# A change to a kernel

A Trainium2 kernel in raw Bass. Each change is traced through the code before it is run; then its result is given, and at the end why.

## The inputs

From the reference program:

~~~python
D_MODEL = 1024
BATCH = 1
SEQ = 512
DEPTH = 2
N_MEM = 256
N_MIXERS = 2
N_A = (DEPTH + 1) // 2
N_B = DEPTH // 2
MIX_WIDTH = D_MODEL
MEM_HEADS = 4
MEM_HEAD_DIM = MIX_WIDTH // 4 // MEM_HEADS
MEM_WIDTH = MEM_HEADS * MEM_HEAD_DIM
MIXER_WIDTH = MIX_WIDTH - MEM_WIDTH
GLA_HEADS = 4
GLA_DV = MIXER_WIDTH // GLA_HEADS
GLA_DK = GLA_DV // 2
GLA_HK = GLA_HEADS * GLA_DK
GLA_GATE_RANK = 16
GLA_GATE_TAU = 16.0
GLA_CHUNK = 64
GLA_IN = 2 * GLA_HK + MIXER_WIDTH + GLA_GATE_RANK + MEM_WIDTH + MIX_WIDTH
DIL_GROUPS = ((128, 1), (512, 4), (2048, 16))
DIL_HEADS = 6
DIL_HEAD_DIM = MIXER_WIDTH // DIL_HEADS
DIL_IN = len(DIL_GROUPS) * 3 * MIXER_WIDTH + MEM_WIDTH + MIX_WIDTH
ROPE_THETA = 500000.0
ROPE_DIM = DIL_HEAD_DIM // 4
NORM_EPS = 1e-6
CTX_LEN = 256
GRID_W = 64
HG_WIDTH = D_MODEL // 2
HG_DIM = 128
HG_HEADS = HG_WIDTH // HG_DIM
CHUNK = 64
DA_WIDTH = D_MODEL // 4
DA_HEADS = 4
DA_V = DA_WIDTH // DA_HEADS
DA_QK = DA_V // 2
Q_BLOCK = 128
FT_GROUPS = 4
def setup_inputs(seed=0):
    out = dict(first_inputs(seed))
    for name, value in second_inputs(seed + 1).items():
        if name != "x":
            out[name + "_2"] = value
    return out
def setup_inputs(seed=0):
    import zlib
    import numpy as np
    out = dict(_drawn_inputs(seed))
    spreads = {}
    factors = {'mem_norm_w': 8.0,
     'norm_w': 2.813,
     'b_gate': 2.694,
     'gla_norm_w': 5.505,
     'norm_g_2': 3.02,
     'hg_lb_logits_2': 8.0,
     'hg_onorm_2': 8.0,
     'da_subln_2': 8.0}
    for name, (base, spread) in spreads.items():
        noise = np.random.default_rng([zlib.crc32(name.encode()), seed]).standard_normal(out[name].shape)
        drawn = base * np.exp(spread * noise) if base else spread * noise
        out[name] = __import__('jax').numpy.asarray(drawn.astype(out[name].dtype))
    for name, factor in factors.items():
        out[name] = (out[name] * factor).astype(out[name].dtype)
    return out
~~~

## The kernel

This version passes the check below. Parts that the changes do not touch are left out, as marked.

~~~python
# ... lines 1 to 4 stand in the diff
import concourse.bass as bass
from concourse import mybir
F32 = mybir.dt.float32
F32R = mybir.dt.float32r
BF16 = mybir.dt.bfloat16
U16 = mybir.dt.uint16
ALU = mybir.AluOpType
ACT = mybir.ActivationFunctionType
AX = mybir.AxisListType.X
# ... lines 14 to 38 left out
        lo, hi = CW[name]
# ... lines 40 to 90 left out
        self.steps, self.count = [], Counter()
    def add(self, kind, *key):
        self.count[kind] += 1
        self.steps.append((kind, self.count[kind], key))
        return self.count[kind]
class Ring:
    def __init__(self, *aps):
        self.aps, self.until, self.busy, self.i = list(aps), [() for _ in aps], [False] * len(aps), 0
    def full(self):
        return all(self.busy)
    def take(self):
        assert not self.full()
        while self.busy[self.i % len(self.aps)]:
            self.i += 1
        j = self.i % len(self.aps)
        self.i += 1
        self.busy[j] = True
        return j, self.aps[j], self.until[j]
    def done(self, j, *points):
        self.until[j], self.busy[j] = points, False
# ... lines 111 to 113 left out
    def wait_ge(self, name, value):
        if self.met.get(name, 0) < value:
            self.met[name] = value
            self.o.wait_ge(self.sems(name), value)
    def wait_all(self, points):
        for name, value in points:
            self.wait_ge(name, value)
# ... lines 121 to 124 left out
    def activation(self, out, in_, func, **kw):
        need = ACT_SET.get(func)
        if need is not None and need != self.loaded:
            self.o.preload_act_table_set(need)
            self.loaded = need
        return self.o.activation(out, in_, func, **kw)
def interleave(jobs, width):
    live, jobs = [], list(jobs)
    while live or jobs:
        while jobs and len(live) < width:
            live.append(jobs.pop(0))
        for j in list(live):
            if next(j, "end") == "end":
                live.remove(j)
def together(lead, follow, rate, start=0):
    for _ in range(start):
        next(follow, None)
    due = 0
    for _ in lead:
        due += rate
        while due >= 1:
            due -= 1
            next(follow, None)
    for _ in follow:
        pass
class Chunk:
    def __init__(self, slot, view, ready, until, loads):
        self.slot, self.view, self.ready, self.until, self.loads = slot, view, ready, until, loads
class Proj:
    def __init__(self, out, pairs, need, until, copies, free):
        self.out, self.pairs, self.need, self.until, self.copies, self.free = out, pairs, need, until, copies, free
        self.n, self.done = 0, []
# ... lines 157 to 162 left out
        self.K, self.V, self.nt, self.q, self.dirs, self.v, self.outs, self.b = K, V, nt, q, dirs, v, outs, bufs
        self.pair, self.turn, self.prod, self.out, self.need, self.vneed = pair, turn, prod, out, need, vneed
        self.state, self.q_ready, self.steps, self.lv, self.am, self.slots = {}, {}, [], {}, {}, {}
        self.gate = None
        self.cum, self.kt, self.dec = {}, {}, {}
def build(nc, A, out, dump=None):
    with ExitStack() as ctx:
        made = {}
        def sem(name):
            if name not in made:
                made[name] = ctx.enter_context(nc.semaphore("s_" + name))
            return made[name]
        PS = ctx.enter_context(nc.psum_tensor("PS", [128, 8, 512], F32))[:, :, :]
        top = [-(-nc.sbuf_base // 32) * 32]
        def at(name, offset, cols, dt=F32):
# ... lines 178 to 185 left out
        MISC = sb("MISC", 128)
        STAT = sb("STAT", 64 * 8)
        X = sb("X", 4096)
        XC = sb("XC", 2048)
        HT = sb("HT", 8 * 768)
        WR = sb("WR", 2 * 4096)
        HNB = sb("HNB", 1024)
        EX = sb("EX", 4096)
        AR_AT = top[0]
        ARN = (nc.sbuf_usable_end - AR_AT) // 4
        AR = at("AR", AR_AT, ARN)
        XSP = nc.dram_tensor("x_spill", (128, 6144), F32, kind="Internal").ap()
        class Arena:
            def __init__(self, base=AR, size=ARN, at=0):
                self.at, self.base, self.size = at, base, size
            def get(self, cols):
                assert self.at + cols <= self.size, (self.at, cols, self.size)
                self.at += cols
                return self.base[:, self.at - cols:self.at]
# ... lines 205 to 212 left out
        MX = EX[:, 0:2048].rearrange("p (i n) -> p i n", i=2)
        hk = lambda k: HT3[:, k, :]
        xt = lambda i: X3[:, i, :] if i < 4 else XC3[:, i - 4, :]
        NBG, GNW, SUBC, LB = MISC[0:96, 0:4], MISC[:, 4:7], MISC[:, 7:9], MISC[:, 9:11]
# ... lines 217 to 228 left out
        def stat(base, size, n):
            j = 8 * (base + (n - 1) % size)
            return STAT[:, j:j + 8]
        bank = lambda b: PS[:, b, :]
        def banks(*ids):
            return Ring(*[bank(b) for b in ids])
        def pair(b):
            return PS[:, b:b + 2, :]
        P = Plan()
# ... lines 238 to 260 left out
        def proj(out_, pairs, chunk, need, until, copies, free=()):
# ... lines 262 to 278 left out
        def tok(act_k, i, chunk, c0, n, ring, need, dst, eng, scale=None, free=(), K=8):
# ... lines 280 to 284 left out
        def feat(act_k, lo, hi, chunk, c0, m, ring, need, dst, eng, scale=None, free=(), K=8):
# ... lines 286 to 317 left out
        ar = Arena()
# ... lines 319 to 321 left out
        ar = Arena()
# ... lines 323 to 326 left out
        th = norms([Norm(MX[:, i, :], [HT3], 128 * i, vec("mem_norm"), None, [("mem", 16)]) for i in range(2)])
# ... lines 328 to 383 left out
        def project_out(BRv, nb, tiles, gain, extra, wout, copy_to, need=None, after=None, taken=()):
# ... lines 385 to 422 left out
        def modulation(l, halves, mbank, tbank, halves_until=(), m_until=(), t_until=()):
            hring, mb, tb = Ring(*halves), Ring(bank(mbank)), Ring(bank(tbank))
            hring.until, mb.until, tb.until = [halves_until, halves_until], [m_until], [t_until]
            for c in range(12):
                w = load(A["w_mod_2"][l][:, 512 * c:512 * c + 512], 8, 512)
                jh, half, h_until = hring.take()
                j, m, until = mb.take()
                for p in proj(m[0:2, :], [(CV[:, k, :], w.view[:, k, :]) for k in range(8)], w, [], until,
                              [("d", half, m[0:2, :], None)], h_until):
                    yield
                mb.done(j, *p.done)
                yield
                j, t, until = tb.take()
                n = P.add("mod", l, c, half, t, until, p)
                hring.done(jh, ("mod_t", n))
                tb.done(j, ("mod_d", n))
        ar = Arena(at=first_base)
        BR1 = ar.get(4096).rearrange("p (i n) -> p i n", i=4)
        QM1 = ar.get(1024).rearrange("p (f n) -> p f n", f=2)
        qkf = ar.get(8 * 512).rearrange("p (f n) -> p f n", f=8)
        VG = ar.get(4 * 768).rearrange("p (i n) -> p i n", i=4)
        LGA = ar.get(4 * 512).rearrange("p (f n) -> p f n", f=4)
        at0 = ar.at
        GL = ar.get(512)
        WGU = ar.get(384)
# ... lines 448 to 460 stand in the diff
                jk, kh, kh_until = b["KH"].take()
                jt, kt, kt_until = b["KT"][d].take()
                js, sp, sp_until = b["SP"][d].take()
                jq, qh, qh_until = b["QH"][d].take()
                jd, dec, dec_until = b["DEC"][d].take()
                H.kt[d], H.dec[d] = kt, dec
                H.state[d] = dict(sp=sp[0:K, 0:nt * V].rearrange("p (i n) -> p i n", n=V), until=sp_until, at={})
                H.slots[d] = (jt, js, jq, jd)
                n = P.add("hp1", H, d, kh[0:K, 0:H.nt * 128], kh_until, dec, dec_until, qh[0:K, 0:nt * 128], qh_until)
                H.cum[d] = ("hp_c", n)
                yield
                n = P.add("hp2", H, d, kh[0:K, 0:128 * nt], qh[0:K, 0:128 * nt])
                H.q_ready[d] = (qh, ("hp_p", n))
                yield
                got = []
                for a in range(0, nt, 4):
                    e = min(nt, a + 4)
                    j, bk, until = H.turn.take()
                    m = P.add("hp3", H, d, a, e, kh, kt, bk, until, kt_until, ("hp_m", n))
                    H.turn.done(j, ("hp_v", m))
                    got.append(("hp_v", m))
                    yield
# ... lines 483 to 489 stand in the diff
                some = H.steps[g0:g0 + per]
                j, bk, until = H.turn.take()
                n = P.add("hp4", H, some, bk, until)
                yield
                for s_, (a, d) in enumerate(some):
                    order = H.dirs[d][3]
                    m = P.add("hp5", H, a, d, bk[0:K, V * s_:V * s_ + V], n)
                    H.state[d]["at"][order[a + 1]] = ("hp_u", m)
                    H.state[d]["last"] = ("hp_u", m)
# ... lines 499 to 506 stand in the diff
            for d in range(len(H.dirs)):
                j, xb, until = H.b["X"][d].take()
                n = P.add("hl1", H, i, d, xb, until)
                H.lv[i][d] = dict(j=j, xb=xb, exped=("hl_e", n))
        def levels_weigh(H, at_):
            i = H.outs[at_]
            for d in range(len(H.dirs)):
                n = P.add("hl2", H, i, d, H.lv[i][d])
                H.lv[i][d]["weighed"] = [("hl_p", n), ("hl_q", n)]
        def levels_multiply(H, i):
            for d in range(len(H.dirs)):
                L = H.lv[i][d]
# ... lines 519 to 522 left out
        def levels_reduce(H, i):
            H.am[i] = []
            for d in range(len(H.dirs)):
                if d:
                    yield
                L = H.lv[i][d]
                jm, M, m_until = H.b["M"].take()
# ... lines 530 to 540 left out
        def output_end(H, i, n, j, bk):
            m = P.add("hoe", H, i, bk, n)
# ... lines 543 to 548 stand in the diff
                if at_ + 1 < len(H.outs):
                    levels_begin(H, at_ + 1)
                yield
                late = i
# ... lines 553 to 558 left out
            n, j, bk = output(H, late)
            output_end(H, late, n, j, bk)
# ... lines 561 to 567 stand in the diff
        th = norms([Norm(X3[:, i, :], [HT3], 128 * i, vec("norm"), None, [("x", 16)]) for i in range(4)])
        r = banks(0, 1, 2, 3, 4, 5, 6, 7)
# ... lines 570 to 593 left out
        for h, H in enumerate(glas):
# ... lines 595 to 615 left out
        ar = Arena(at=first_base)
# ... lines 617 to 624 left out
        th = norms([Norm(X3[:, i, :], [HT3], 128 * i, vec("norm", 8), None, []) for i in range(4)])
# ... lines 626 to 632 left out
        tring = banks(5, 6)
        oring.until[0], tring.until[1] = r.until[1], r.until[0]
        SG, RT, SB, PTb = Ring(*SGs), Ring(*RTs), Ring(*SBs), Ring(*PTbs)
        sall, sall_until = PS[:, 0:3, :], [(("norm_m", 2 * P.count["norm2"]),)]
        lring.until[0] = sall_until[0]
# ... lines 638 to 667 left out
                    def late(sg=sg, jg=jg, n=n, s_=s_, i=i):
                        j, tb, until = tring.take()
                        eng = eng_of(i)
                        turn_counts["q" + eng] += 1
                        m = P.add("qturn", [sg[:, 128 * gg:128 * gg + 128] for gg in range(3)], tb, until, ("rope_d", n),
                                  QK[:, 3 * s_:3 * s_ + 3, 128 * i:128 * i + 128], eng, free)
                        SG.done(jg, ("qturn_p", m))
                        tring.done(j, ("qturn_" + eng, turn_counts["q" + eng]))
                        done.append(tring.until[j][0])
                    yield
            qk_done[h] = done
        class Att:
            pass
# ... lines 681 to 752 left out
        def scale_cols(ar, l, j, gc):
            cols = [ar.get(8) for _ in range(2)]
            for who in range(2):
                n = P.add("cols", cols[who], modcol(l, j, who), gc)
            return cols, ("cols", n)
        def add_normed(y, i, GV, need):
# ... lines 759 to 809 stand in the diff
            w2 = A["w_in_2"][l]
            gc = lambda j: gcol(l, j)
            ar = Arena()
            BR = ar.get(6 * 768).rearrange("p (i n) -> p i n", i=6)
            FTT = ar.get(2 * 768).rearrange("p (f n) -> p f n", f=2)
            base = ar.at
            cols, cneed = scale_cols(ar, l, 1, gc(0))
            th = norms([Norm(xt(i), [HT3], 128 * i, cols[i // 4], modcol(l, 0, i // 4), [cneed, *xneed]) for i in range(6)])
# ... lines 818 to 825 stand in the diff
                lring.until[b_] = (("norm_m", 2 * P.count["norm2"]),)
            w = load(w2[:, 2560:3072], 8, 512)
            for i in range(6):
# ... lines 829 to 836 left out
                j, tb, until = tring.take()
# ... lines 838 to 849 left out
            for who, (n, name, tiles0, off) in enumerate(((T, "k_dft", 0, 0), (TC, "k_dftc", 4, 512))):
# ... lines 851 to 863 left out
                for f in range(2):
                    j, bk, until = tring.take()
                    p = proj_now(bk[:, 0:n], [(cs64[:, 128 * c:128 * c + 128], PQ[:, c, f, 0:n]) for c in range(2)], None, ready, until,
                                 [(eng_of(f), FTT[:, f, off:off + n], bk[:, 0:n], None)])
# ... lines 868 to 875 stand in the diff
                    if b_:
                        return X[:, 768 * n:768 * n + 768] if n < 5 else XC[:, 768 * (n - 5):768 * (n - 4)]
# ... lines 878 to 898 stand in the diff
                w = load([(0, 128, w2[:, 128 * h:128 * h + 128]), (128, 128, w2[:, 1536 + 128 * h:1536 + 128 * h + 128]),
                          (256, 128, w2[:, 2048 + 128 * h:2048 + 128 * h + 128])], 8, 384)
# ... lines 901 to 923 left out
                w = load([(0, 128, w2[:, 512 + 128 * h:512 + 128 * h + 128]), (128, 128, w2[:, 1024 + 128 * h:1024 + 128 * h + 128])], 8, 256)
                yield
# ... lines 926 to 976 stand in the diff
            GV, gneed = residual_rows(ar, l, 2, gc(1))
            ON = vec("hg_onorm", l, 1)
# ... lines 979 to 990 left out
            TT = 128 * nt
# ... lines 992 to 995 left out
            HH = [k3(HR[:, 8 * TT * p_:8 * TT * (p_ + 1)], 8) for p_ in range(2)]
            xar = Arena(EX, 4096)
            cols, cneed = scale_cols(xar, l, 4, gc(2))
            tmps = [xar.get(512) for _ in range(2)]
            th = norms([Norm(xt(i), HH, 128 * i, cols[i // 4], modcol(l, 3, i // 4), [cneed]) for i in range(nt)], tmps)
# ... lines 1001 to 1098 left out
        def pe_program(e):
            mm = lambda o, l, r, start, stop: e.o.matmul(o, l, r, start=start, stop=stop, skip_group_check=True)
            def turn(bk, ins):
                for i, a in enumerate(ins):
                    m = e.o.transpose(bk[0:a.shape[1], 128 * i:128 * i + a.shape[0]], a, ident[0:a.shape[0], 0:a.shape[0]])
                return m
            def group(o, pairs):
                for i, (l, r) in enumerate(pairs):
                    m = mm(o, l, r, i == 0, i == len(pairs) - 1)
                return m
# ... lines 1109 to 1112 left out
                e.o.drain().then_inc(sem("fence"))
# ... lines 1114 to 1170 left out
            def hl3(n, H, i, d, L, until):
                k = H.dirs[d][0]
                x3 = L["xb"][0:H.K, :].rearrange("p (l n) -> p l n", l=7)
                sv = L["S"].rearrange("p b n -> p (b n)").rearrange("p (l n) -> p l n", l=8)
# ... lines 1175 to 1179 left out
            def ho(n, H, i, bk, until):
                e.wait_all(until)
                pairs = [(Am, H.v[i]) for _, Am, _ in H.am[i]]
                for _, _, ready in H.am[i]:
                    e.wait_ge(*ready)
                for d in range(len(H.dirs)):
                    if i in H.state[d]["at"]:
                        e.wait_ge(*H.state[d]["at"][i])
                        e.wait_ge(*H.q_ready[d][1])
                        pairs.append((H.q_ready[d][0][0:H.K, 128 * i:128 * i + 128], H.state[d]["sp"][:, i, :]))
                group(bk[:, 0:H.V], pairs).then_inc(sem("ho"))
            def qturn(n, ins, tb, until, ready, to, eng, free):
                e.wait_ge(*ready)
                e.wait_all(until)
                turn(tb, ins).then_inc(sem("qturn_p"))
# ... lines 1195 to 1200 left out
            def da_t(n, a, x, lo, hi, tb, until, eng):
                e.wait_ge("da_e", x)
                e.wait_all(until)
                turn(tb, [a.p[:, 128 * j:128 * j + 128] for j in range(lo, hi)]).then_inc(sem("da_t"))
            def da_o(n, a, x, groups, ob, until, to):
                e.wait_all(groups)
                e.wait_all(until)
                group(ob[:, 0:128], [(a.t[:, 128 * j:128 * j + 128], a.v[j]) for j in range(a.nk)]).then_inc(sem("da_o"))
            def rr(n, gv, cl, dg, c):
                b = (n - 1) % 2
                e.wait_ge("rr_a" if b else "rr_d", (n - 1) // 2)
# ... lines 1212 to 1233 stand in the diff
                    for sp_, (lo, hi) in enumerate(spans):
                        p = ubank[q_, sp_][1]
                        for kk in range(2):
                            k = 2 * c + kk
                            first = c == 0 and kk == 0 and not (sp_ == 1 and q_ % 2 == 1)
# ... lines 1239 to 1251 left out
            return dict(setup=setup, fence=fence, norm2=norm2, pj0=pj0, pj1=pj1, ma_s=ma_s, ma_t=ma_t, ma_o=ma_o, turn=turn_, mod=mod,
                        gl=gl, hp3=hp3, hp4=hp4, hl3=hl3, ho=ho, qturn=qturn, da_s=da_s, da_t=da_t, da_o=da_o, rr=rr, df_s=df_s,
                        df_t=df_t, df_o=df_o, up=up, dn=dn, dump=dumped(e))
        def act_program(e):
            def rstd(st, n, count, name, v):
                e.wait_ge(name, v)
                e.activation(st[:, n:2 * n], st[:, 0:n], ACT.Ln, scale=1.0 / count, bias=eps).then_inc(sem(name))
                e.wait_ge(name, v + 1)
                e.activation(st[:, n:2 * n], st[:, n:2 * n], ACT.Exp, scale=-0.5).then_inc(sem(name))
# ... lines 1261 to 1270 left out
                e.o.drain().then_inc(sem("fence"))
# ... lines 1272 to 1344 left out
            def qturn(n, ins, tb, until, ready, to, eng, free):
                if eng == "a":
# ... lines 1347 to 1349 left out
                    e.activation(to, tb[:, 0:128 * w].rearrange("p (g n) -> p g n", g=w), ACT.Copy).then_inc(sem("qturn_a"))
            def da_x(n, a):
# ... lines 1352 to 1354 left out
                e.activation(p, p, ACT.Exp, bias=st[:, 1:2], accum_out=st[:, 2:3]).then_inc(sem("da_e"))
            def da_t(n, a, x, lo, hi, tb, until, eng):
                if eng == "a":
                    e.wait_ge("da_t", n)
                    e.wait_all(a.t_until)
                    e.activation(a.t[:, 128 * lo:128 * hi], tb[:, 0:128 * (hi - lo)], ACT.Copy).then_inc(sem("da_ca"))
            def fnorm(n, i):
                st = stat(28, 4, n)
                e.activation(HNB, X3[:, i, :], ACT.Square, accum_out=st[:, 0:1]).then_inc(sem("fn_a"))
                rstd(st, 1, D, "fn_a", 3 * n - 2)
            def rr(n, gv, cl, dg, c):
                if n % 2 == 0:
                    e.wait_ge("rr_p", 4 * n)
                    e.activation(gv, bank(1), ACT.Copy).then_inc(sem("rr_a"))
            def an(n, y, x, gv, need):
                st = stat(32, 4, n)
                e.wait_all(need)
# ... lines 1372 to 1393 stand in the diff
                e.activation(kf, lg, ACT.Sigmoid, scale=-1.0).then_inc(sem("hg_s"))
                e.activation(lg, lg, ACT.Sigmoid).then_inc(sem("hg_s"))
            def hq(n, q, ready):
# ... lines 1397 to 1404 left out
            def cv(n, o, src, ready, until):
                e.wait_ge(*ready)
                e.wait_all(until)
                e.activation(o[:, 0], src, ACT.Copy).then_inc(sem("cv_a"))
# ... lines 1409 to 1414 left out
            def gt_end(n, late, a_until):
                hi, lo, v, m, _ = late
# ... lines 1417 to 1422 left out
        def dve_program(e):
            tt, ts, stt, copy = e.o.tensor_tensor, e.o.tensor_scalar, e.o.scalar_tensor_tensor, e.o.tensor_copy
# ... lines 1425 to 1468 left out
                e.o.drain().then_inc(sem("fence"))
# ... lines 1470 to 1653 left out
            def da_t(n, a, x, lo, hi, tb, until, eng):
# ... lines 1655 to 1662 left out
            def da_o(n, a, x, groups, ob, until, to):
                e.wait_ge("da_o", n)
                e.wait_ge("da_r", x)
                ts(to, ob[:, 0:128], stat(20, 8, x)[:, 3:4], None, ALU.mult).then_inc(sem("da_f"))
            def fnorm(n, i):
# ... lines 1668 to 1671 left out
            def rr_c(n, to, m, g):
                tt(to, m, g, ALU.mult).then_inc(sem("rr_c"))
            def rr(n, gv, cl, dg, c):
                e.wait_ge("rr_c", c)
                for k in range(4):
                    e.wait_ge("rr_p", 4 * (n - 1) + k - 1)
                    ts(dg[k % 2], ident, cl[:, k:k + 1], None, ALU.mult).then_inc(sem("rr_g"))
                if n % 2:
                    e.wait_ge("rr_p", 4 * n)
                    copy(gv, bank(0)).then_inc(sem("rr_d"))
            def cols(n, to, m, g):
                stt(to, m, 1.0, g, ALU.add, ALU.mult).then_inc(sem("cols"))
            def an(n, y, x, gv, need):
                st = stat(32, 4, n)
                e.wait_ge("an_a", 3 * n)
                e.wait_all(need)
# ... lines 1688 to 1717 stand in the diff
            def hg(n, lg, kf, low, onem, ready, free):
                e.wait_ge("hg_s", 2 * n - 1)
                ts(kf, kf, onem, None, ALU.mult).then_inc(sem("hg_k"))
                e.wait_ge("hg_s", 2 * n)
                ts(lg, lg, onem, low, ALU.mult, ALU.add).then_inc(sem("hg_u"))
                e.wait_ge("hg_u", n)
                ts(lg, lg, 1e-19, None, ALU.max).then_inc(sem("hg_l"))
            def cv(n, o, src, ready, until):
                e.wait_ge(*ready)
                e.wait_ge("cv_a", n)
                tt(o[:, 1], src, o[:, 0].bitcast(F32), ALU.subtract).then_inc(sem("cv_d"))
            def gt(n, v, pg, pu, up_n, until, late, a_until):
# ... lines 1730 to 1732 left out
                tt(v, v, pu, ALU.mult).then_inc(sem("gt_m"))
            def gt_end(n, late, a_until):
                hi, lo, v, m, _ = late
                e.wait_ge("gt_h", m)
                tt(lo, v, hi.bitcast(F32), ALU.subtract).then_inc(sem("gt_l"))
            def dn(n, o, ac, tk, bk, need, y, first, before):
                e.wait_ge("dn", n)
                if first:
                    copy(y, bk).then_inc(sem("dn_d"))
                else:
                    e.wait_ge("dn_d", before)
                    tt(y, y, bk, ALU.add).then_inc(sem("dn_d"))
            return dict(setup=setup, fence=fence, norm1=norm1, norm2=norm2, pj1=pj1, ma_x=ma_x, ma_t=ma_t, ma_f=ma_f, ga=ga, turn=turn_, mod=mod,
                        gl=gl, hp1=hp1, hp2=hp2, hp5=hp5, hl1=hl1, hl2=hl2, hl4=hl4, hoe=hoe, rope_d=rope_d, rope_a=rope_a, qturn=qturn,
                        da_x=da_x, da_t=da_t, da_o=da_o, fnorm=fnorm, rr_c=rr_c, rr=rr, cols=cols, an=an, df_x=df_x, df_w=df_w, df_o=df_o,
                        df_f=df_f, qzero=qzero, hg=hg, cv=cv, gt=gt, gt_end=gt_end, dn=dn, dump=dumped(e))
        def pool_program(e):
            tt = e.o.tensor_tensor
            def fence(n):
                e.o.drain().then_inc(sem("fence"))
                e.wait_ge("fence", 4 * n)
            def hp2(n, H, d, kh, qh):
                e.wait_ge("hp_x", n)
                tt(qh, H.q, qh, ALU.mult).then_inc(sem("hp_p"))
# ... lines 1757 to 1765 left out
        def sp_program(e):
            def setup(n):
                for to, src in CONST_LOADS:
                    e.o.dma_start(to, src).then_inc(sem("const"), 16)
                e.o.dma_start(MX, A["mem"].rearrange("o (i p) n -> p (o i) n", p=128)).then_inc(sem("mem"), 16)
                e.o.dma_start(X3, A["x"].rearrange("o (i p) n -> p (o i) n", p=128)).then_inc(sem("x"), 16)
                e.o.dma_start(XC3, A["ctx_2"].rearrange("o (i p) n -> p (o i) n", p=128)).then_inc(sem("xc"), 16)
# ... lines 1773 to 1776 left out
            def ld(n, name, to, src, fences, need):
# ... lines 1778 to 1783 left out
            def store(n, fences):
# ... lines 1785 to 1787 left out
                e.wait_ge("dump", 16 * P.count["dump"])
# ... lines 1789 to 1793 left out
        rows = {"mem_norm": A["mem_norm_w"].rearrange("(a n) -> a n", n=128),
# ... lines 1795 to 1808 left out
        CONST_LOADS += [(LAMR[:, 128 * l:128 * l + 128],
                         A["da_lambda_2"][l:l + 1].rearrange("o a n -> o (a n)").broadcast_to([128, 128])) for l in range(2)]
        CONST_N = 16 * len(CONST_LOADS)
# ... lines 1812 to 1818 stand in the diff
            for kind, n, key in P.steps:
                if kind in handlers:
# ... lines 1821 to 1824 left out
def kernel(**inputs):
# ... lines 1826 to 1830 left out
    arrays, A = {}, {}
    for name in _INS:
        a = _np.ascontiguousarray(inputs[name])
        arrays[f"in_{name}"] = a
        A[name] = nc.dram_tensor(f"in_{name}", a.shape, _mybir.dt.from_np(a.dtype), kind="ExternalInput").ap()
    for name, a in zip(("k_const", "k_dft", "k_dftc", "k_mask"), shape_tables()):
        arrays[name] = a
        A[name] = nc.dram_tensor(name, a.shape, _mybir.dt.from_np(a.dtype), kind="ExternalInput").ap()
# ... lines 1839 to 1842 left out
~~~

## The check

Each version is built for the chip and then run in the instruction-level simulator with its race detector on. The run must end, and the outputs must be finite and agree with the reference within bounds. A version can fail by a data race, a semaphore race, a deadlock, NaN or inf, wrong values, a read of memory that it has not written, or a refusal by the build. The simulator fills memory that was never written with NaN and refuses most reads of bytes that still belong to an earlier tile. The race detector takes semaphore waits and drains, with what follows from them, as order. Queue order serves between TensorE's matmuls and transposes, except in the row-tile case below; on another engine it does not order a compute instruction's write after an earlier compute instruction's read, whatever the distance. It also counts as data races, when nothing orders them, two engines on one PSUM bank and 32-partition quadrant, reads included; two matmuls from different row tiles of one tiling mode into one bank and quadrant; and two Pool instructions in which different Q7 cores both read or both write the same 16 partitions, the cores being counted from each operand's start partition. A wait on an engine's compute instruction covers its earlier compute instructions. Most reads of SBUF or PSUM bytes last written under another tensor's name are refused, padding included.

## Change 1, to the kernel above

~~~diff
--- before.py
+++ after.py
@@ -1,4 +1,5 @@
 import math
+import itertools
 from collections import Counter
 from contextlib import ExitStack
 import numpy as np
@@ -448,13 +449,16 @@
         TMP = ar.get(2 * 512).rearrange("p (f n) -> p f n", f=2)
         PBs, PTs = [ar.get(256) for _ in range(4)], [ar.get(256) for _ in range(4)]
         ar.at = at0
-        def rec_bufs(ar, K, V, nt, nd, mask):
+        def rec_bufs(K, V, nt, nd, mask, early, late):
             TT = 128 * nt
-            both = dict(X=[Ring(*[ar.get(7 * 128) for _ in range(2)]) for _ in range(nd)], KH=Ring(ar.get(TT)),
-                        M=Ring(*[ar.get(1024) for _ in range(2)]), A=Ring(*[ar.get(128) for _ in range(2 * nd)]),
-                        mask=ar.get(512 * nd).bitcast(BF16), mask_need=mask)
-            return [dict(both, KT=[Ring(ar.get(K * nt)) for _ in range(nd)], SP=[Ring(ar.get(nt * V)) for _ in range(nd)],
-                         QH=[Ring(ar.get(TT)) for _ in range(nd)], DEC=[Ring(ar.get(8)) for _ in range(nd)]) for _ in range(2)]
+            def own(get):
+                return dict(KT=[Ring(get(K * nt)) for _ in range(nd)], SP=[Ring(get(nt * V)) for _ in range(nd)],
+                            QH=[Ring(get(TT)) for _ in range(nd)], DEC=[Ring(get(8)) for _ in range(nd)])
+            both = dict(KH=Ring(early(TT)), mask=early(512 * nd).bitcast(BF16), mask_need=mask)
+            first = own(early)
+            both.update(X=[Ring(*[late(7 * 128) for _ in range(2)]) for _ in range(nd)], M=Ring(*[late(1024) for _ in range(2)]),
+                        A=Ring(*[late(128) for _ in range(2 * nd)]))
+            return [dict(both, **first), dict(both, **own(late))]
         def prepare(H):
             K, V, nt, b = H.K, H.V, H.nt, H.b
             for d, (k, lg, rev, order) in enumerate(H.dirs):
@@ -483,7 +487,6 @@
                 b["KH"].done(jk, ("hp_t", m))
                 H.state[d]["kt_ready"] = got[-1]
                 H.steps += [(a, d) for a in range(nt - 1)]
-            levels_begin(H, 0)
             H.steps.sort()
             per = 512 // V
             for g0 in range(0, len(H.steps), per):
@@ -499,8 +502,6 @@
                     b["KT"][d].done(H.slots[d][0], ("hp_g", n))
                     b["DEC"][d].done(H.slots[d][3], ("hp_u", m))
                 H.turn.done(j, ("hp_u", m))
-            levels_weigh(H, 0)
-            yield
         def levels_begin(H, at_):
             i = H.outs[at_]
             H.lv[i] = {}
@@ -543,6 +544,8 @@
             H.out.done(j, ("hoe", m))
         def recur(H):
             late = None
+            levels_begin(H, 0)
+            levels_weigh(H, 0)
             for at_, i in enumerate(H.outs):
                 levels_multiply(H, i)
                 end = (late, *output(H, late)) if late is not None else None
@@ -561,7 +564,7 @@
             for d in range(len(H.dirs)):
                 H.b["SP"][d].done(H.slots[d][1], ("ho", n))
                 H.b["QH"][d].done(H.slots[d][2], ("ho", n))
-        gb = rec_bufs(ar, 96, 192, 4, 1, ("mask", 16))
+        gb = rec_bufs(96, 192, 4, 1, ("mask", 16), ar.get, ar.get)
         n = P.count["fence"]
         P.add("ld", "mask", gb[0]["mask"].bitcast(U16), A["k_mask"][:, 0:1024], n, ())
         P.add("ld", "wgu", WGU[0:16, :], A["w_gate_up"].rearrange("o a n -> (o a) n"), n, ())
@@ -759,51 +762,42 @@
             P.add("an", y, xt(i), GV[:, 0 if i < 4 else 1, :], need)
         arp = con("arope").rearrange("p (c i a n) -> p c i a n", c=2, i=4, a=2)
         cs64 = con("cs64")
-        RATE = (1.05, 1.35)
+        RATE, FILL = ((1.2, 1.05, 1.05, 1), (0.8, 1.35, 1.35, 1)), ((0.4, 0.75), (0, 0.9))
         xneed = [("xc", 16)]
         spilled = [0]
-        def attention_stage(l, both, nt, QKT, DV, BR):
-            sring, tring = Ring(pair(0), pair(2)), banks(4, 5)
-            PA, PTb = Ring(*PAs), Ring(*PTds)
-            def job(i, h):
-                lat = i < 4
-                a = Att()
-                a.keys, a.nk, a.l = ([(0, 512), (512, 768)] if lat else [(512, 768)]), (6 if lat else 2), l
-                while PA.full() or PTb.full():
-                    yield
-                jp, a.p, a.p_until = PA.take()
-                jt, a.t, a.t_until = PTb.take()
-                a.n = []
-                for m_ in range(2):
-                    while sring.full():
-                        yield
-                    j, s_, until = sring.take()
-                    f, o = h // 2, (h % 2) * 64 + 32 * m_
-                    sv = s_.rearrange("p b n -> p (b n)")
-                    n = P.add("df_s", sv, [(QKT[o:o + 32, f, 128 * i:128 * i + 128], QKT[o:o + 32, 2 + f, lo:hi]) for lo, hi in a.keys], until)
-                    yield
-                    a.n.append(P.add("df_x", a, m_, sv, n))
-                    sring.done(j, ("df_e", a.n[-1]))
-                yield
-                n = P.add("df_w", a)
-                yield
-                for lo in range(0, a.nk, 4):
-                    hi = min(a.nk, lo + 4)
-                    j, tb, until = tring.take()
-                    m = P.add("df_t", a, lo, hi, tb, until, n)
-                    tring.done(j, ("df_c", m))
-                yield
-                k0 = 0 if lat else 4
-                j, ob, until = tring.take()
-                n = P.add("df_o", a, [DV[:, k0 + j_, 64 * h:64 * h + 64] for j_ in range(a.nk)], ob, until, m)
-                tring.done(j, ("df_y", n))
-                PTb.done(jt, ("df_o", n))
-                yield
-                n = P.add("df_q", a, n)
-                yield
-                n = P.add("df_f", a, n, BR[:, i, 512 + 64 * h:576 + 64 * h])
-                PA.done(jp, ("df_f", n))
-            return [job(i, h) for i in range(nt) for h in range(4)]
+        def attention_stage(l, tiles, QKT, DV, BR, PAs, PTds, SQ, fill):
+            def finish(a):
+                P.add("df_t", a)
+                fill(a.i)
+                P.add("df_o", a)
+                if a.h == 3:
+                    P.add("df_q", a, SQ)
+            last, ended = None, None
+            for i in tiles:
+                for h in range(4):
+                    a = Att()
+                    a.i, a.h, a.l = i, h, l
+                    a.spans, a.k0, a.nk = ([(0, 512), (512, 768)], 0, 6) if i < 4 else ([(512, 768)], 4, 2)
+                    n = P.count["df_s"]
+                    a.p, a.t = PAs[n % 2], PTds[n % 2]
+                    f, o = h // 2, (h % 2) * 64
+                    a.q = [QKT[o + 32 * m:o + 32 * m + 32, f, 128 * i:128 * i + 128] for m in range(2)]
+                    a.k = [QKT[o + 32 * m:o + 32 * m + 32, 2 + f, :] for m in range(2)]
+                    a.v = [DV[:, a.k0 + j, 64 * h:64 * h + 64] for j in range(a.nk)]
+                    a.o, a.rows = BR[:, i, 512 + 64 * h:576 + 64 * h], BR[:, i, 512:768]
+                    P.add("df_s", a)
+                    P.add("df_x", a)
+                    fill(i)
+                    P.add("df_w", a)
+                    if last:
+                        finish(last)
+                    fill(i)
+                    if ended:
+                        P.add("df_f", ended)
+                    ended = last if last and last.h == 3 else None
+                    last = a
+            finish(last)
+            P.add("df_f", last)
         for l in range(2):
             both = l == 0
             nt = 6 if both else 4
@@ -818,8 +812,9 @@
             U = ar.get(6 * 256).rearrange("p (i n) -> p i n", i=6)
             QKT = ar.get(4 * 768).rearrange("p (f n) -> p f n", f=4)
             DV = ar.get(6 * 256).rearrange("p (i n) -> p i n", i=6)
+            PAs, PTds = [ar.get(1536) for _ in range(2)], [ar.get(768) for _ in range(2)]
+            early_at = ar.at
             SG, RT = Ring(*[ar.get(512) for _ in range(2)]), Ring(*[ar.get(1024) for _ in range(2)])
-            PAs, PTds = [ar.get(1536) for _ in range(3)], [ar.get(768) for _ in range(3)]
             PQ = ar.get(2 * 2 * 512).rearrange("p (c f n) -> p c f n", c=2, f=2)
             lring, tring = banks(0, 1, 2, 3), banks(4, 5)
             for b_ in range(4):
@@ -868,8 +863,13 @@
                     tring.done(j, *p.done)
                 pq_until = (("pj", p.n),)
             fence()
-            da = attention_stage(l, both, nt, QKT, DV, BR)
-            ar.at = base
+            n = P.count["fence"]
+            P.add("ld", "spill", XSP[:, 0:4096], X, n, ())
+            spilled[0] += 16
+            if both:
+                P.add("ld", "spill", XSP[:, 4096:6144], XC, n, ())
+                spilled[0] += 16
+            ends, ar.at = ar.size, base
             sets = []
             for b_ in range(2):
                 def get(n, b_=b_):
@@ -878,21 +878,25 @@
                     return EX[:, 768 * n:768 * n + 768] if n < 5 else ar.get(768)
                 t6 = [get(n) for n in range(7)]
                 sets.append((t6[0], t6[1:3], t6[3:5], t6[5].rearrange("p (i n) -> p i n", i=6), t6[6].rearrange("p (i n) -> p i n", i=6)))
-            set_until = [(), ()]
-            hb = rec_bufs(ar, 128, 128, 6, 2, ("mask", 16 * (l + 2)))
+            set_until = [(), (("spill", spilled[0]),)]
+            early, beside = Arena(at=early_at), Arena(at=ar.at, size=early_at)
+            def late(cols):
+                return (beside if beside.at + cols <= early_at else early).get(cols)
+            hb = rec_bufs(128, 128, 6, 2, ("mask", 16 * (l + 2)), early.get, late)
+            SQ = AR[:, early.at - 256:early.at]
+            P.add("ld", "mask", hb[0]["mask"].bitcast(U16), A["k_mask"], n, ())
             spans = [(0, 512), (512, 768)]
-            started = set()
             prr = banks(6, 7)
             hpair, hturn, hout = Ring(pair(0), pair(2)), banks(4), banks(5)
             heads = []
             for h in range(4):
                 QF, KF, LG, VH, GH = sets[h % 2]
                 H = Head(128, 128, 6, QF, [(KF[0], LG[0], 0, [4, 5, 0, 1, 2, 3]), (KF[1], LG[1], 1, [5, 4, 3, 2, 1, 0])],
-                         [VH[:, i, :] for i in range(6)], list(range(nt)), hb[h % 2], hpair, hturn, None, hout, [], [])
+                         [VH[:, i, :] for i in range(6)], list(range(nt)), hb[h % 2], hpair, hturn if h else prr, None, hout, [], [])
                 H.to = [BR[:, i, 128 * h:128 * h + 128] for i in range(nt)]
                 H.gate = [GH[:, i, :] for i in range(nt)]
                 heads.append(H)
-            def project(h, w2=w2, both=both, l=l, sets=sets, heads=heads, prr=prr, started=started, th=th, set_until=set_until):
+            def project(h, prep=iter(()), w2=w2, both=both, l=l, sets=sets, heads=heads, prr=prr, th=th, set_until=set_until):
                 QF, KF, LG, VH, GH = sets[h % 2]
                 H = heads[h]
                 free = set_until[h % 2]
@@ -926,51 +930,46 @@
                 for d in range(2):
                     P.add("hl", LG[d], n - 1 + d)
                 H.need += [("hl", P.count["hl"]), ("hg_k", n), ("hq", nq)] + ([] if both else [("qzero", P.count["qzero"])])
-                prep = prepare(H)
                 for i in range(6):
                     j, bk, until = prr.take()
                     p = proj_now(bk[:, 0:256], [(hk(k)[:, 128 * i:128 * i + 128], w.view[:, k, :]) for k in range(8)], w, th, until,
                                  [("a", VH[:, i, :], bk[:, 0:128], None), ("a", GH[:, i, :], bk[:, 128:256], None)], free)
                     prr.done(j, *p.done)
-                    if h:
-                        next(prep)
-                        if i % 3 == 2:
-                            next(prep)
+                    next(prep, None)
+                    if i % 3 == 2:
+                        next(prep, None)
                     yield
                 H.vneed += [p.done[-1]]
                 P.add("hv", GH.rearrange("p i n -> p (i n)"), p.done[-1])
                 H.gneed = ("hv", P.count["hv"])
-                started.add(h)
-                if h == 0:
-                    yield
                 yield from prep
             def main(h, heads=heads, set_until=set_until):
                 yield from recur(heads[h])
                 set_until[h % 2] = (("hoe", P.count["hoe"]), ("ho", P.count["ho"]), ("hl_p", P.count["hl2"]), ("hl_q", P.count["hl2"]))
-            first = project(0)
-            def ahead():
-                while 0 not in started:
-                    next(first)
-                    yield
-            interleave(da[:3] + [ahead()] + da[3:], 4)
+            filling = itertools.chain(project(0), prepare(heads[0]), project(1))
+            due = [0]
+            def fill(i, filling=filling, due=due, l=l):
+                due[0] += FILL[l][i < 4]
+                while due[0] >= 1:
+                    due[0] -= 1
+                    next(filling, None)
+            attention_stage(l, [4, 5, 0, 1, 2, 3] if both else [0, 1, 2, 3], QKT, DV, BR, PAs, PTds, SQ, fill)
+            for _ in filling:
+                pass
             fence()
-            n = P.count["fence"]
-            P.add("ld", "mask", hb[0]["mask"].bitcast(U16), A["k_mask"], n, ())
-            P.add("ld", "spill", XSP[:, 0:4096], X, n, ())
-            P.add("ld", "spill", XSP[:, 4096:6144], XC, n, ())
-            spilled[0] += 32
-            set_until[1] = (("spill", spilled[0]),)
-            interleave([first], 1)
-            def later_mod(set_until=set_until, prr=prr):
-                return modulation(1, [EX[0:2, 512 * i:512 * i + 512] for i in range(2)], 6, 7, set_until[0], prr.until[0], prr.until[1])
+            def later_mod(prr=prr):
+                return modulation(1, [HNB[0:2, 512:1024], XC[0:2, 1536:2048]], 6, 7, (), prr.until[0], prr.until[1])
+            follow = [itertools.chain(prepare(heads[1]), later_mod() if both else ()),
+                      project(2, prepare(heads[2])), project(3, prepare(heads[3])), iter(())]
             for h in range(4):
-                follow = project(h + 1) if h < 3 else later_mod() if both else iter(())
-                together(main(h), follow, RATE[l], 1)
+                together(main(h), follow[h], RATE[l][h], 1)
             fence()
             n = P.count["fence"]
             P.add("ld", "spill", X, XSP[:, 0:4096], n, (("spill", spilled[0]),))
-            P.add("ld", "spill", XC, XSP[:, 4096:6144], n, ())
-            spilled[0] += 32
+            spilled[0] += 16
+            if both:
+                P.add("ld", "spill", XC, XSP[:, 4096:6144], n, ())
+                spilled[0] += 16
             xneed = [("spill", spilled[0])]
             ar.at = base
             Y = ar.get(6 * 1024).rearrange("p (i n) -> p i n", i=6)
@@ -1212,22 +1211,23 @@
                 for k in range(4):
                     e.wait_ge("rr_g", 4 * (n - 1) + k + 1)
                     mm(bank(b)[:, 128 * k:128 * k + 128], ones, dg[k % 2], True, True).then_inc(sem("rr_p"))
-            def df_s(n, sv, pairs, until):
-                e.wait_all(until)
-                c = 0
-                for q, k in pairs:
-                    w = k.shape[1]
-                    m = e.o.matmul(sv[:, c:c + w], q, k, start=True, stop=True)
-                    c += w
+            def df_s(n, a):
+                e.wait_ge("df_e", 2 * (n - 1))
+                for lo, hi in a.spans:
+                    b = 0 if lo == a.spans[0][0] else 1
+                    for m_ in range(2):
+                        m = e.o.matmul(bank(2 * m_ + b)[:, 0:hi - lo], a.q[m_], a.k[m_][:, lo:hi], start=True, stop=True)
                 m.then_inc(sem("df_s"))
-            def df_t(n, a, lo, hi, tb, until, w):
-                e.wait_ge("df_w", w)
-                e.wait_all(until)
-                turn(tb, [a.p[:, 128 * j:128 * j + 128] for j in range(lo, hi)]).then_inc(sem("df_t"))
-            def df_o(n, a, vals, ob, until, c):
-                e.wait_ge("df_c", c)
-                e.wait_all(until)
-                group(ob[:, 0:64], [(a.t[:, 128 * j:128 * j + 128], vals[j]) for j in range(a.nk)]).then_inc(sem("df_o"))
+            def df_t(n, a):
+                e.wait_ge("df_w", n)
+                e.wait_ge("df_c", n - 1)
+                e.wait_ge("df_y", n - 1)
+                for lo in range(0, a.nk, 4):
+                    m = turn(bank(4 + lo // 4), [a.p[:, 128 * j:128 * j + 128] for j in range(lo, min(a.nk, lo + 4))])
+                m.then_inc(sem("df_t"))
+            def df_o(n, a):
+                e.wait_ge("df_c", n)
+                group(bank(5)[:, 256:320], [(a.t[:, 128 * j:128 * j + 128], a.v[j]) for j in range(a.nk)]).then_inc(sem("df_o"))
             def up(n, o, c, HH, ubank, spans, need):
                 e.wait_all(need)
                 for q_ in range(4):
@@ -1372,22 +1372,23 @@
                 e.wait_ge("an_y", n - 4)
                 e.activation(HNB, y, ACT.Square, accum_out=st[:, 0:1]).then_inc(sem("an_a"))
                 rstd(st, 1, D, "an_a", 3 * n - 2)
-            def df_x(n, a, m_, sv, s):
-                st = stat(36, 8, a.n[0])
-                e.wait_ge("df_m", n)
-                e.wait_all(a.p_until)
-                e.activation(a.p[:, 768 * m_:768 * m_ + 128 * a.nk], sv[:, 0:128 * a.nk], ACT.Exp, bias=st[:, m_:m_ + 1],
-                             scale=32.0 ** -0.5, accum_out=st[:, 2 + m_:3 + m_]).then_inc(sem("df_e"))
-            def df_t(n, a, lo, hi, tb, until, w):
+            def df_x(n, a):
+                st = stat(36, 8, n)
+                e.wait_ge("df_t", n - 2)
+                for m_ in range(2):
+                    e.wait_ge("df_m", 2 * n - 1 + m_)
+                    sv = PS[:, 2 * m_:2 * m_ + 2, :].rearrange("p b n -> p (b n)")[:, 0:128 * a.nk]
+                    e.activation(a.p[:, 768 * m_:768 * m_ + 128 * a.nk], sv, ACT.Exp, bias=st[:, m_:m_ + 1], scale=32.0 ** -0.5,
+                                 accum_out=st[:, 2 + m_:3 + m_]).then_inc(sem("df_e"))
+            def df_t(n, a):
                 e.wait_ge("df_t", n)
-                e.wait_all(a.t_until)
-                e.activation(a.t[:, 128 * lo:128 * hi], tb[:, 0:128 * (hi - lo)], ACT.Copy).then_inc(sem("df_c"))
-            def df_q(n, a, o):
-                st = stat(44, 8, n)
-                e.wait_ge("df_y", o)
-                e.wait_ge("df_f", n - 8)
-                e.activation(a.p[:, 64:128], a.p[:, 0:64], ACT.Square, accum_out=st[:, 0:1]).then_inc(sem("df_q"))
-                rstd(st, 1, 64, "df_q", 3 * n - 2)
+                e.wait_ge("df_o", n - 2)
+                for lo in range(0, a.nk, 4):
+                    hi = min(a.nk, lo + 4)
+                    m = e.activation(a.t[:, 128 * lo:128 * hi], bank(4 + lo // 4)[:, 0:128 * (hi - lo)], ACT.Copy)
+                m.then_inc(sem("df_c"))
+            def df_q(n, a, sq):
+                rstd(stat(44, 8, n), 4, 64, "df_q", 4 * n - 3)
             def hg(n, lg, kf, low, onem, ready, free):
                 e.wait_ge(*ready)
                 e.wait_all(free)
@@ -1688,30 +1689,36 @@
                 stt(y, y, st[:, 1:2], gv, ALU.mult, ALU.mult).then_inc(sem("an_y"))
                 e.wait_ge("an_y", n)
                 tt(x, x, y, ALU.add)
-            def df_x(n, a, m_, sv, s):
-                st = stat(36, 8, a.n[0])
-                e.wait_ge("df_s", s)
-                e.wait_ge("df_w", AN_W[id(a)] - 4)
-                e.o.tensor_reduce(st[:, m_:m_ + 1], sv[:, 0:128 * a.nk], AX, ALU.max).then_inc(sem("df_v"))
-                e.wait_ge("df_v", n)
-                ts(st[:, m_:m_ + 1], st[:, m_:m_ + 1], -(32.0 ** -0.5), None, ALU.mult).then_inc(sem("df_m"))
+            def df_x(n, a):
+                st = stat(36, 8, n)
+                e.wait_ge("df_s", n)
+                for m_ in range(2):
+                    sv = PS[:, 2 * m_:2 * m_ + 2, :].rearrange("p b n -> p (b n)")[:, 0:128 * a.nk]
+                    e.o.tensor_reduce(st[:, m_:m_ + 1], sv, AX, ALU.max).then_inc(sem("df_v"))
+                    e.wait_ge("df_v", 2 * n - 1 + m_)
+                    ts(st[:, m_:m_ + 1], st[:, m_:m_ + 1], -(32.0 ** -0.5), None, ALU.mult).then_inc(sem("df_m"))
             def df_w(n, a):
-                st = stat(36, 8, a.n[0])
-                e.wait_ge("df_e", a.n[1])
+                st = stat(36, 8, n)
+                e.wait_ge("df_e", 2 * n)
                 e.o.reciprocal(st[:, 4:6], st[:, 2:4]).then_inc(sem("df_r"))
-                e.wait_ge("df_r", 3 * n - 2)
-                ts(st[:, 5:6], st[:, 5:6], LB[:, a.l:a.l + 1], None, ALU.mult).then_inc(sem("df_r"))
-                e.wait_ge("df_r", 3 * n - 1)
+                e.wait_ge("df_r", 2 * n - 1)
                 p0, p1 = a.p[:, 0:128 * a.nk], a.p[:, 768:768 + 128 * a.nk]
-                ts(p1, p1, st[:, 5:6], None, ALU.mult).then_inc(sem("df_r"))
-                e.wait_ge("df_r", 3 * n)
+                ts(p1, p1, st[:, 5:6], LB[:, a.l:a.l + 1], ALU.mult, ALU.mult).then_inc(sem("df_r"))
+                e.wait_ge("df_r", 2 * n)
                 stt(p0, p0, st[:, 4:5], p1, ALU.mult, ALU.subtract).then_inc(sem("df_w"))
-            def df_o(n, a, vals, ob, until, c):
+            def df_o(n, a):
                 e.wait_ge("df_o", n)
-                copy(a.p[:, 0:64], ob[:, 0:64]).then_inc(sem("df_y"))
-            def df_f(n, a, q, to):
-                e.wait_ge("df_q", 3 * q)
-                ts(to, a.p[:, 0:64], stat(44, 8, q)[:, 1:2], None, ALU.mult).then_inc(sem("df_f"))
+                copy(a.o, bank(5)[:, 256:320]).then_inc(sem("df_y"))
+            def df_q(n, a, sq):
+                st = stat(44, 8, n)
+                e.wait_ge("df_y", 4 * n)
+                tt(sq, a.rows, a.rows, ALU.mult).then_inc(sem("df_q"))
+                e.wait_ge("df_q", 4 * n - 3)
+                e.o.tensor_reduce(st[:, 0:4], sq.rearrange("p (h n) -> p h n", h=4), AX, ALU.add).then_inc(sem("df_q"))
+            def df_f(n, a):
+                e.wait_ge("df_q", 4 * n)
+                v = a.rows.rearrange("p (h n) -> p h n", h=4)
+                tt(v, v, stat(44, 8, n)[:, 4:8].unsqueeze(2).broadcast_to([128, 4, 64]), ALU.mult)
             def qzero(n, q, free):
                 e.wait_all(free)
                 e.o.memset(q, 0.0).then_inc(sem("qzero"))
@@ -1812,7 +1819,6 @@
         lbw = [SC[:, 128 + 8 * i:136 + 8 * i].rearrange("p (d a) -> p d a", d=2) for i in range(6)]
         LAM_AT, LB_AT = (8, 12), 17
         DEC_N = {(id(k_[0]), k_[1]): n_ for kind, n_, k_ in P.steps if kind == "hp1"}
-        AN_W = {id(k_[0]): n_ for kind, n_, k_ in P.steps if kind == "df_w"}
         for engine, wrap, program in ((nc.tensor, Queue, pe_program), (nc.scalar, ActQueue, act_program),
                                       (nc.vector, Queue, dve_program), (nc.gpsimd, Queue, pool_program), (nc.sync, Queue, sp_program)):
             handlers = program(wrap(engine, sem))
~~~

### Trace

**Step 1. The diff in order.**
- `import itertools` is added.
- `rec_bufs` takes two allocators, `early` and `late`, and splits the buffers between them.
- `prepare` loses `levels_begin`, `levels_weigh` and its last yield; `recur` gains both calls.
- The GLA call of `rec_bufs` passes `ar.get` twice.
- `attention_stage` becomes one straight software pipeline: scores in banks 0-3, transposes in banks 4 and 5, output in bank 5 columns 256:320.
- PAs and PTds go from three to two, and `early_at` marks the space after them.
- The spill of X and XC and the mask load move ahead of attention. XC is spilled and restored only when `both`.
- Head 0 turns through `prr`; `later_mod` moves to follow[0] with halves in HNB and XC.
- PE, ACT and DVE handlers for `df_s/x/w/t/o/q/f` are rewritten. Semaphore df_q gains a fourth increment, and the first two now come from DVE.
- `AN_W` goes.

**Step 2. Arena layout.** Do early buffers touch anything that attention reads? After `base` come cols (16), U (1536), QKT (3072), DV (1536), PAs (3072) and PTds (1536), so early_at = base + 10768. The early set is KH 768, mask 1024, own 4624, in all 6416, over the old SG, RT and PQ, which are dead after `fence()`. Set 0 takes base..base+1536 for VH and GH, which covers cols and most of U but stops short of QKT at base+1552. `beside` has 9232 columns. X 3584, M 2048, A 512, KT 1536 and SP 1536 make 9216; the two QH go to early; the two DEC end at exactly 9232. The end is base + 10768 + 6416 + 1536 = base + 18720. The old layout ended at base + 1536 + 7936 + 9248 = base + 18720, so space has not grown. SQ is the last 256 columns of head 1's second QH, which `prepare(heads[1])` writes only after the second fence.

**Step 3. Spill.** In layer 0 two stores bring "spill" to 32. `set_until[1]` waits for 32 before X or XC is overwritten, and the restores bring it to 64. Layer 1 stores once (80) and restores once (96). Each wait asks for the full total of everything issued, so a partial count cannot meet it.

**Step 4. Scores.** `df_s` waits `df_e >= 2(n-1)`. For head 0 the two maps sit at rows 0 and 32, for head 1 at rows 64 and 96; these are different row tiles. Map m writes banks 2m and 2m+1, so two row tiles in flight never share a bank. The next head's row tiles return to the same banks only after both Exps of n-1, and those follow DVE's maxima through df_m. For i ≥ 4 there is one span, 256 columns, b = 0. This closes at the df_e wait.

**Step 5. Probabilities and transposes.** With two slots, Exp n overwrites the p read by transposes n-2, and `e.wait_ge("df_t", n - 2)` covers that. The copy into a.t waits `df_o` n-2. PE's `df_t` waits df_w n, df_c n-1 and df_y n-1, so bank 5 is free both of ACT's copy and of DVE's read. `df_o` waits df_c n before it writes bank 5.

Issue order for trip n is s(n), x(n), w(n), t(n-1), o(n-1). PE s(n) needs Exps n-1, already issued on ACT; ACT's t(n-1) needs PE t(n-1), which needs w(n-1). No cycle appears. In df_w the two increments of df_r per n give 2n-1 and 2n, matching its waits.

**Step 6. The grouped norm: does each df_q value name one producer?** DVE's `df_q` runs:
- `tt(sq, a.rows, a.rows, ALU.mult).then_inc(sem("df_q"))`, which makes the count 4n-3;
- `e.wait_ge("df_q", 4 * n - 3)`;
- `e.o.tensor_reduce(st[:, 0:4], ...).then_inc(sem("df_q"))`, which should make 4n-2.

ACT then runs `rstd(stat(44, 8, n), 4, 64, "df_q", 4 * n - 3)`. Its body is `e.wait_ge(name, v)`, then Ln of `st[:, 0:n]` into `st[:, n:2*n]` with an increment, then `e.wait_ge(name, v + 1)`, then Exp with an increment.

For n = 1, the square takes df_q to 1. DVE's reduce waits for 1, and ACT's Ln also waits for 1. Both are released by the same increment: the reduce writes st[:, 0:4] while Ln reads st[:, 0:4].

Could another wait order them? ACT's earlier waits in the attention handlers concern df_t, df_o and df_m, all satisfied before this reduce. On DVE nothing between square and reduce waits on ACT's Ln. Compare `an`: Square makes 3n-2 and rstd is given 3n-2, the value after the last write of the sum. Here the sum's value is 4n-2, and 4n-3 was passed. The suspicion stands: a read and a write of the same STAT bytes on two engines with nothing between.

**Step 7. What follows from it.** The second wait, for 4n-2 = 2, can be met by the reduce or by Ln, whichever lands first. Exp may then start before Ln has finished, so that wait is also a semaphore race. Ln may also see a slot not yet written at n = 1, hence NaN, or an older sum for n > 8. `df_f` waits 4n and gets all four increments, so nothing hangs.

**Step 8. Remaining places.** `df_f` uses a broadcast view of st[:, 4:8] as a second SBUF tensor input, legal with both starting at partition 0. `df_q` waits df_y 4n before it reads the four heads' rows: the fourth head's copy has then landed.

`later_mod` uses banks 6 and 7 through its own rings, then `project(2)` takes them through `prr`, whose `until` still names the points from before. The last mod_d read of bank 7 on DVE is thus not named. Whether an hl3 wait on DVE comes between depends on whether `project` yields right after its first load, on lines left out. This is possible and not settled; it comes later than step 6 in any case.

HNB's columns 512:1024 against the output norm also rest on lines left out.

**Step 9. Weighing.** The fault of step 6 holds on every schedule and is met at the first group of four heads in layer 0's attention. Between two engines the race detector takes only waits and drains, with what follows from them, as order, and none stands between the reduce's write and Ln's read. The ambiguous wait for 4n-2 comes after Ln is issued, and NaN is a consequence. The forecast is a data race on the STAT slot between DVE's `tensor_reduce` and ACT's Ln, with a semaphore race on df_q as the nearest rival.

Verdict before the run: it fails with a data race (chance of passing: 4 in 100).

### Result

The version failed with a data race.

~~~text
RaceCondition: Single-core race (core 0)
WRITE(AR_61) without proper synchronization with prior op WRITE(AR_61) that updates s_mask to 16, but this WRITE only waited on s_mask >= 0. Both are SDMA packets (numbered per (queue, engine) ring, over the whole run, in the order their producers registered them): prior is packets on HWDGE queue of SP (qSPDynamicHW) engines 0,1,2,3,4,5,6,7,8,9,10,11,12,13,14,15 (#23 on engine 0); current is packets on HWDGE queue of SP (qSPDynamicHW) engines 0,1,2,3,4,5,6,7,8,9,10,11,12,13,14,15 (#24 on engine 0): the two DMAs spray these bytes over their engines differently (or the simulator does not know wh [cut]
Prior Instruction I-23289 :  SP DMACopy wait:S[s_fence]>=8 out=[dt.uint16@AR_61_set+33792:[[50028, 128], [1, 1024]]] in=[dt.uint16@k_mask_set:[[2048, 128], [1, 1024]]] queue=qSPDynamicHW mode=Copy oob_is_err=True cce_op=AluOpType.bypass single_packet=False ant_dge_precooked=True  update:S[s_mask]+=16
Current Instruction I-23290 :  SP DMACopy out=[dt.float32@AR_61_set+16896:[[25014, 16], [1, 384]]] in=[dt.float32@in_w_gate_up_set:[[384, 16], [1, 384]]] queue=qSPDynamicHW mode=Copy oob_is_err=True cce_op=AluOpType.bypass single_packet=False ant_dge_precooked=True  update:S[s_wgu]+=16
Prior Instruction Traceback:
  File
~~~

## Trying a fix

The message, cut after "the simulator does not know wh", names two SP loads. The mask goes to AR uint16 column 33792, which is float column 16896, and WGU also goes to float column 16896. Both start after fence 8 and nothing orders them. GL starts at at0 = 16384 and WGU at at0+512; `ar.at = at0` then reuses the space. Formerly X 1792, KH 512, M 2048 and A 256 put the mask at at0+4608, past PTs, which end at at0+3968. The new `rec_bufs` takes KH 512 and then the mask, straight onto WGU. The GLA call passing `ar.get` twice sets this off. A repair can place the early buffers clear of the scratch: late ones take 5768 columns from at0, early ones 2696 after them. Two further faults of ordering are mended: step 6's `4 * n - 3`, and step 8's unnamed mod_d read of bank 7, which is only likely.

~~~diff
--- before.py
+++ after.py
@@ -565,5 +565,8 @@
                 H.b["SP"][d].done(H.slots[d][1], ("ho", n))
                 H.b["QH"][d].done(H.slots[d][2], ("ho", n))
-        gb = rec_bufs(96, 192, 4, 1, ("mask", 16), ar.get, ar.get)
+        gar = Arena(at=at0 + 5768)
+        gb = rec_bufs(96, 192, 4, 1, ("mask", 16), gar.get, ar.get)
+        assert ar.at == at0 + 5768
+        ar.at = gar.at
         n = P.count["fence"]
         P.add("ld", "mask", gb[0]["mask"].bitcast(U16), A["k_mask"][:, 0:1024], n, ())
@@ -964,4 +967,6 @@
             for h in range(4):
                 together(main(h), follow[h], RATE[l][h], 1)
+                if both and h == 0:
+                    prr.until = [tuple(u) + (("mod_d", P.count["mod"]),) for u in prr.until]
             fence()
             n = P.count["fence"]
@@ -1389,5 +1394,5 @@
                 m.then_inc(sem("df_c"))
             def df_q(n, a, sq):
-                rstd(stat(44, 8, n), 4, 64, "df_q", 4 * n - 3)
+                rstd(stat(44, 8, n), 4, 64, "df_q", 4 * n - 2)
             def hg(n, lg, kf, low, onem, ready, free):
                 e.wait_ge(*ready)
~~~

The mask now lies past at0+5768, clear of WGU, TMP, PBs and PTs, and the total stays 8464 columns, ending at 24848 of 25014. Only X, M and A reuse the scratch, and they are written in the level stage. Ln now waits for the reduce and Exp for Ln, and the next projection names the last mod_d. The risk left is a further race in later_mod's use of HNB or in the new attention pipeline, both partly on left-out lines. Chance of passing: 62 in 100.

The patched version deadlocked.

~~~text
DeadlockException: Deadlock detected!
simulate(): machine quiescent with 58 timeline(s) still parked — deadlock:
  core 0 I-13192: parked on SemWait { wait: SyncWait { sync_type: semaphore, id: 196, ant_name: Some("s_df_q"), wait_mode: sem_ge_imm, wait_value: Some(2), wait_reg: None }, receive_overhead_ns: 8 }
  core 0 I-13194: parked on DeviceAcquire { device: Engine { engine: Activation, component: WAIT_STAGE }, role: OTHER, parts: DeviceParts { mask: 65535, mode: 0 } }
  core 0 I-13196: parked on DeviceAcquire { device: Engine { engine: Activation, component: WAIT_STAGE }, role: OTHER, parts: DeviceParts { mask: 65535, mode: 0 } }
  core 0 I-13198: parked on DeviceAcquire { device: Engine { engine: Activation, component: WAIT_STAGE }, role: OTHER, parts: DeviceParts { mask: 65535, mode: 0 } }
[cut]
~~~

### A second try, on top of the first

The first fault is gone: the mask no longer meets WGU, and a second fault that it hid now shows, beside which the first patch fell short. ACT's I-13192 is parked on s_df_q >= 2, which is `4 * n - 2` for n = 1 in rstd; the other printed ACT lines queue behind it, and the list of 58 is cut. Both of the first two increments belong to DVE's new `df_q`, the square and the reduce. Handlers are looked up by `if kind in handlers`, and the dict that `dve_program` returns goes from `df_o=df_o` to `df_f=df_f` with no `df_q`: formerly DVE had none. So the change defined the function and never registered it, the count stays 0, and even a wait for 1 would hang. The repair must register it. The PE dict holds df_s, df_t and df_o, and DVE's other df handlers are listed.

~~~diff
--- before.py
+++ after.py
@@ -1758,5 +1758,5 @@
                         gl=gl, hp1=hp1, hp2=hp2, hp5=hp5, hl1=hl1, hl2=hl2, hl4=hl4, hoe=hoe, rope_d=rope_d, rope_a=rope_a, qturn=qturn,
                         da_x=da_x, da_t=da_t, da_o=da_o, fnorm=fnorm, rr_c=rr_c, rr=rr, cols=cols, an=an, df_x=df_x, df_w=df_w, df_o=df_o,
-                        df_f=df_f, qzero=qzero, hg=hg, cv=cv, gt=gt, gt_end=gt_end, dn=dn, dump=dumped(e))
+                        df_q=df_q, df_f=df_f, qzero=qzero, hg=hg, cv=cv, gt=gt, gt_end=gt_end, dn=dn, dump=dumped(e))
         def pool_program(e):
             tt = e.o.tensor_tensor
~~~

DVE now runs the square, 4n-3, and the reduce, 4n-2; ACT's Ln makes 4n-1 and Exp 4n, which `df_f` awaits. SQ and the STAT slot are reused only after that wait. `df_y` at 4n is reached without ACT's `df_q`, so no cycle remains. What could still fail is later code not yet run: later_mod's halves, the spill reuse in layer 1, or a ring point on a left-out line. Chance of passing: 66 in 100.

The patched version passed the check.

The run confirms the whole patch in the simulator, not on a chip. It cures both faults and gives up no part of the change. The first forecast's "Ln now waits for the reduce" was false at that point: DVE issued no reduce until `df_q` was registered. For the same reason its "Two further faults of ordering are mended" claimed too much: the new count alone mended nothing. The mod_d points rest on a guess at left-out lines. No run tested them alone, so they are not proven and may add more order than needed, bank 6 included.

## Why change 1 failed

By the Trainium skill's DMA page one queue does not order a DMA's write after an earlier DMA's write; a wait on the earlier one's completion semaphore does. Before the change the distance in columns protected the two loads.

On a chip WGU's 16 by 384 block lies wholly inside the mask, so one order erases WGU and the other spoils part of the mask.

The hang follows from the code: a step runs on an engine only if that engine's returned dict names its kind.

The trace in hindsight. The forecast of a data race was right, but it rested on a wrong cause. Step 1 noted "passes `ar.get` twice", yet Step 2 added up only the second `rec_bufs` call.

Step 1, "the first two now come from DVE", and Step 6, "the square takes df_q to 1" and "Both are released by the same increment", are false: DVE's returned dict lacked `df_q`, so its square and reduce were never issued. Step 7, "gets all four increments, so nothing hangs", is false; the first try's run hung there. Step 9, "holds on every schedule", falls with them. So do Step 1's "gains a fourth increment", Step 6's "DVE's `df_q` runs" and its race between reduce and Ln, and Step 7's race on the second wait and its NaN: ACT's Ln was never released. Step 8's "`df_q` waits df_y 4n before it reads the four heads' rows" is false for the same reason: that wait stood in the unissued handler.

The 4n-3 was wrong but latent; the patched version has 4n-2 and registers `df_q`. Step 8's doubt on banks 6 and 7 rested on left-out lines. No run settles it: the patched version adds the mod_d point to both entries of `prr.until`, and was not run without it.

To carry over. When a shared allocation helper is reordered, recompute every call's offsets, above all a call that starts at a rewound arena pointer, against what is loaded there. When a handler is added to an engine's program, check that the returned dict names it.
